# A change to a kernel

A Trainium2 kernel in raw Bass. Each change is traced through the code before it is run; then its result is given, and at the end why.

## The inputs

From the reference program:

~~~python
D_MODEL = 1024
BATCH = 1
SEQ = 1024
DEPTH = 2
DEC_BATCH = 8
DEC_SEQ = 4
PAST_LEN = 1024
PAGE_SIZE = 128
MIX_WIDTH = D_MODEL
HEAD_DIM = 64
RET_HEADS = 4
RET_V = MIX_WIDTH // 4 // RET_HEADS
RET_QK = RET_V // 2
RET_THETA = 10000.0
HG_HEADS = 4
HG_V = MIX_WIDTH // 4 // HG_HEADS
HG_K = HG_V
SWA_HD = HEAD_DIM
SWA_HEADS = (MIX_WIDTH // 2) // SWA_HD
SWA_KV = 2
SWA_GROUP = SWA_HEADS // SWA_KV
WINDOW = 128
SWA_BUF = WINDOW
ROT_DIM = SWA_HD // 4
ROPE_THETA = 500000.0
CHUNK = 128
D_FF = 4 * D_MODEL
ALPHA = (2.0 * DEPTH) ** 0.25
BETA = (8.0 * DEPTH) ** -0.25
LN_EPS = 1e-5
RMS_EPS = 1e-6
IN_SPLITS = (RET_HEADS * RET_QK, RET_HEADS * RET_QK, RET_HEADS * RET_V, RET_HEADS * RET_V,
             HG_HEADS * HG_K, HG_HEADS * HG_K, HG_HEADS * HG_V, HG_HEADS * HG_V,
             SWA_HEADS * SWA_HD, SWA_KV * SWA_HD, SWA_KV * SWA_HD)
V_PARTS = (2, 6, 10)
IN_COLS = sum(IN_SPLITS)
kernel_name = 'hymba_retention_hgrn2_swa_deepnorm_step'
def setup_inputs(seed: int = 0) -> dict:
    key = jax.random.key(seed)
    ks = jax.random.split(key, 20)
    nrm = jax.random.normal
    col_scale = jnp.concatenate([jnp.full((c,), BETA if i in V_PARTS else 1.0, jnp.float32)
                                 for i, c in enumerate(IN_SPLITS)])
    return {
        'x_prompt': nrm(ks[0], (BATCH, SEQ, D_MODEL), jnp.float32),
        'x_sample': nrm(ks[1], (DEC_BATCH, DEC_SEQ, D_MODEL), jnp.float32),
        'state_ret': 0.5 * nrm(ks[2], (DEPTH, DEC_BATCH, RET_HEADS, RET_QK, RET_V), jnp.float32),
        'state_hgrn': 0.5 * nrm(ks[3], (DEPTH, DEC_BATCH, HG_HEADS, HG_K, HG_V), jnp.float32),
        'cache_swa_k': nrm(ks[4], (DEPTH, DEC_BATCH, SWA_BUF, SWA_KV, SWA_HD), jnp.float32),
        'cache_swa_v': nrm(ks[5], (DEPTH, DEC_BATCH, SWA_BUF, SWA_KV, SWA_HD), jnp.float32),
        'w_in': nrm(ks[6], (DEPTH, D_MODEL, IN_COLS), jnp.float32) * (D_MODEL ** -0.5) * col_scale,
        'w_out': nrm(ks[7], (DEPTH, MIX_WIDTH, D_MODEL), jnp.float32) * (MIX_WIDTH ** -0.5) * BETA,
        'swa_sinks': 0.5 * nrm(ks[8], (DEPTH, SWA_HEADS), jnp.float32),
        'hg_lb_raw': 0.1 * nrm(ks[9], (DEPTH, HG_HEADS * HG_K), jnp.float32),
        'hg_norm_w': 1.0 + 0.1 * nrm(ks[10], (DEPTH, HG_V), jnp.float32),
        'ln_mix_g': 1.0 + 0.1 * nrm(ks[11], (DEPTH, D_MODEL), jnp.float32),
        'ln_mix_b': 0.1 * nrm(ks[12], (DEPTH, D_MODEL), jnp.float32),
        'w_up': nrm(ks[13], (DEPTH, D_MODEL, D_FF), jnp.float32) * (D_MODEL ** -0.5),
        'w_down': nrm(ks[14], (DEPTH, D_FF, D_MODEL), jnp.float32) * (D_FF ** -0.5) * BETA,
        'ln_ffn_g': 1.0 + 0.1 * nrm(ks[15], (DEPTH, D_MODEL), jnp.float32),
        'ln_ffn_b': 0.1 * nrm(ks[16], (DEPTH, D_MODEL), jnp.float32),
    }
def setup_inputs(seed=0):
    import zlib
    import numpy as np
    out = dict(_drawn_inputs(seed))
    spreads = {}
    factors = {'swa_sinks': 125.339, 'hg_norm_w': 3.218}
    for name, (base, spread) in spreads.items():
        noise = np.random.default_rng([zlib.crc32(name.encode()), seed]).standard_normal(out[name].shape)
        drawn = base * np.exp(spread * noise) if base else spread * noise
        out[name] = __import__('jax').numpy.asarray(drawn.astype(out[name].dtype))
    for name, factor in factors.items():
        out[name] = (out[name] * factor).astype(out[name].dtype)
    return out
~~~

## The kernel

This version passes the check below. Parts that the changes do not touch are left out, as marked.

~~~python
from contextlib import ExitStack
from typing import NamedTuple
import numpy as np
import concourse.bass as bass
from concourse import mybir
F32 = mybir.dt.float32
F32R = mybir.dt.float32r
I32 = mybir.dt.int32
F8 = mybir.dt.float8e4
ALU = mybir.AluOpType
ACT = mybir.ActivationFunctionType
AX = mybir.AxisListType.X
P = 128
DM = 1024
KT = DM // P
# ... lines 16 to 19 left out
TOK = SEQ + ROWS_S
CHUNKS = SEQ // P
TILES = CHUNKS + 1
# ... lines 23 to 36 left out
LATE_AT = EARLY * P
# ... lines 38 to 51 left out
HALVES = [64, 32, 16, 8, 4, 2, 1]
# ... lines 53 to 57 left out
LEVEL_AT = {4: (4, 0), 5: (4, 256), 6: (5, 0), 0: (5, 256), 1: (0, 0), 2: (0, 256), 3: (3, 256)}
# ... lines 59 to 67 left out
def shape_constants():
# ... lines 69 to 102 left out
    for i, half in enumerate(HALVES):
        blk, off = np.divmod(np.arange(64), half)
        lo = blk * 2 * half
        m = (p[:, None] >= lo[None]) & (p[:, None] < lo[None] + half)
        lev[:, 0, i] = m
        lev[:, 1, i] = m if half < NL else 0
# ... lines 109 to 120 left out
        self.sem, self.names, self.next = sem, names.split(), 0
# ... lines 122 to 125 left out
    def at(self, name, n):
        return n * len(self.names) + (self.names.index(name) + 2)
    def before(self, n):
        return n * len(self.names) + 1
class Chunk(NamedTuple):
    n: object
    w: object
    p: int
    t: object
# ... lines 135 to 140 stand in the diff
UNITS += [(2, f, c) for f in range(2) for c in range(TCH)]
UP_INDEX = {u: i for i, u in enumerate(UNITS)}
# ... lines 143 to 156 left out
    if (step, place) not in PLACES:
# ... lines 158 to 174 left out
DOWN_PRODUCTS = (Down((0, 0), None, (0, 0), None, 1), Down((1, 1), "S1", (0, 0), "T1", 1),
# ... lines 176 to 178 left out
DCH = 4
# ... lines 180 to 193 left out
def build(nc, A):
    ctx = ExitStack()
    with ctx:
        where = [16512]
        def place(name, shape, dt, at):
            n = 4
            for s in shape[1:]:
                n *= s
            assert at + n <= 229344, (name, at + n)
            return nc.alloc_sbuf_tensor_at(name, shape, dt, offset=at), at + n
# ... lines 204 to 236 left out
        X0 = sb.here[0]
# ... lines 238 to 250 left out
        D0 = X0 + 53376
# ... lines 252 to 276 left out
        s_keep, at = place("s_keep", [P, FBLOCKS, 512], F32, u0)
        t_keep, at = place("t_keep", [P, FBLOCKS, WIDTH], F32, at)
# ... lines 279 to 309 left out
        assert D0 == X0 + 53376 and X0 + 142592 <= XEND
        half_at = (69760, 78464)
        half_hi, half_lo, half_raw = ([[place(f"{name}{j}{s}", [P, DCH, w], dt, X0 + half_at[j] + 4 * DCH * w * part)[0]
                                        for s, (_, w) in enumerate(SIDES)] for j in range(2)]
                                      for name, dt, part in (("half_hi", F32R, 1), ("half_lo", F32R, 0), ("half_raw", F32, 0)))
        u_spare, _ = place("u_spare", [P, KT, TOK], F32, u0)
        def half(part, j, s):
            w = SIDES[s][1]
            if j < 2:
                return {"hi": half_hi, "lo": half_lo, "raw": half_raw}[part][j][s][:]
            return {"hi": u_lo, "lo": u_hi, "raw": u_spare}[part][:, :, 512:512 + w // 2]
        sb = region(X0 + 120960)
        xn0 = sb("xn0", [P, DM])
        sb = region(X0 + 125216)
        xin0 = sb("xin0", [P, DM])
        xn_mix = [xn0, sb("xn1", [P, DM])]
        ln_g = sb("ln_g", [P, DM])
        ln_b = sb("ln_b", [P, DM])
        assert sb.here[0] <= XEND
        sb = region(X0 + 104064)
        xn_ffn = [sb(f"xn_f{i}", [P, DM]) for i in range(2)]
        xn = [xn_mix, xn_ffn]
        lng = [ln_g, sb("ln_g_f", [P, DM])]
        lnb = [ln_b, sb("ln_b_f", [P, DM])]
        assert sb.here[0] <= X0 + 120960
        xin = [[xin0, place("xin1", [P, DM], F32, X0 + 98944)[0]],
               [place(f"xin{i}_f", [P, DM], F32, X0 + a)[0] for i, a in enumerate((49152, 138368))]]
        sb = region(D0)
# ... lines 338 to 345 left out
        wl_hi = [place(f"wl_hi{i}", [P, KT, GROUP_B], F32R, D0 + at)[0] for i, at in enumerate((0, 24576))]
        wl_lo = [place(f"wl_lo{i}", [P, KT, GROUP_B], F32R, D0 + at)[0] for i, at in enumerate((8192, 16384))]
        wl_raw = [place(f"wl_raw{i}", [P, KT, GROUP_B], F32, D0 + at)[0] for i, at in enumerate((8192, 16384))]
        l_flat = place("l_flat", [P, LATE_W], F32, D0 + 32768)[0]
        l_out = [place(f"l_out{i}", [P, 4 * P], F32, X0 + 127008 + 2048 * i)[0] for i in range(2)]
        at = D0 + 16384
        wo_hi = [place(f"wo_hi{i}", [P, KT, P], F32R, at + 8192 * i)[0] for i in range(2)]
# ... lines 353 to 360 stand in the diff
        hb1_at = sb.here[0]
        hb = [hb0, sb("hb1", [P, COLS - 512])]
        hv1_at = sb.here[0]
# ... lines 364 to 385 left out
        assert sb.here[0] <= D0
# ... lines 387 to 421 left out
        s0_r, at = place("s0_r", [P, NB, 64], F32, hb1_at)
        s0_h, at = place("s0_h", [P, 2, NB, 64], F32, at)
        spT, at = place("spT", [P, 2, P], F32, at)
        spN, at = place("spN", [P, 2, P], F32, at)
# ... lines 426 to 436 left out
        parts, _ = place("parts", [P, 512], F32, r_qx_at)
        assert p1 <= mc0 and sb.here[0] <= mc0, (p1, sb.here[0], mc0)
        ps = ctx.enter_context(nc.psum_tensor("ps", [P, 8, 512], F32))
# ... lines 440 to 446 left out
        x0_in = [sem(f"x0_in{t}") for t in range(TILES)]
# ... lines 448 to 457 left out
        sd = Steps(sem("split_dve"), "lo")
# ... lines 459 to 475 left out
        wo_in = [sem(f"wo_in{i}") for i in range(2)]
        wo_hi_done = sem("wo_hi_done")
        wo_lo_done = sem("wo_lo_done")
        out_ready = sem("out_ready")
        out_free = sem("out_free")
# ... lines 481 to 529 left out
        cd = Steps(sem("cat_dve"), "lo")
# ... lines 531 to 536 left out
        dpe = Steps(sem("decode_pe"), "ckT s T w o parts st_r")
        dd = Steps(sem("decode_dve"), "zx x0 x1 s mx m nm sk den rden p0 p1 T o0 o1 r hm h")
        da = Steps(sem("decode_act"), "ck e0 e1 sk T w o0 o1 parts")
# ... lines 540 to 556 left out
        def prompt_chunk(l, i, p):
            return Chunk(n=l * TILES + (i * 2 + p), w=l * CHUNKS + (i * 2 + p), p=p, t=i * 2 + p, rows=P,
                         loads=l * (5 - p) + (i + 1), prompt=True)
        def chunk_at(l, t):
            if not 0 <= t < TILES:
                return None
            return prompt_chunk(l, t // 2, t % 2) if t < CHUNKS else decode_chunk(l)
        def decode_chunk(l):
            return Chunk(n=l * TILES + CHUNKS, w=(l + 1) * CHUNKS, p=0, t=CHUNKS, rows=ROWS_S, loads=(l + 1) * 5,
# ... lines 566 to 570 left out
        def norm_no(l, which, t):
            return (2 * l + which) * TILES + pos(l, which, t)
# ... lines 573 to 577 left out
        def split_no(l, which, t):
            return TILES + norm_no(l, which, t)
# ... lines 580 to 582 left out
        def res_banks(l, which, t):
            if which:
                return 0 if l + 1 == DEPTH and pos(l, which, t) == TILES - 1 else 6
# ... lines 586 to 590 left out
        def stored(l, v):
            return 16 * (v // NHO + 1)
        def late_block(v):
# ... lines 594 to 599 stand in the diff
            return SEVENS * l + b - PLAIN
        def product_done(l, b, i, s):
            return UPS * l + len(UNITS) + 2 * NPROD * (b - PLAIN) + 2 * i + s + 1
# ... lines 603 to 654 left out
        def _(sp):
# ... lines 656 to 705 left out
            def load_x(l, which, t):
                n, p, rows = norm_no(l, which, t), pos(l, which, t) % 2, tile_rows(t)
                if pos(l, which, t) >= 2:
                    sp.wait_ge(nq.sem, nq.at("g", n - 2))
                    sp.wait_ge(na.sem, na.at("sq", n - 2))
                src = "x"
                if l or which:
                    src = "y"
                    before = (l, 0) if which else (l - 1, 1)
                    sp.wait_ge(y_out[pos(*before, t) % 2], y_stores(*before, t))
                sp.dma_start(xin[which][p][0:rows, :], A[src][t * P:t * P + rows, :]).then_inc(x_in[p], 16)
# ... lines 717 to 720 left out
            def load_ln(l, which):
                sp.dma_start(lng[which][:], A[("ln_mix_g", "ln_ffn_g")[which]][l:l + 1, :].broadcast_to([P, DM])).then_inc(ln_in, 16)
                sp.dma_start(lnb[which][:], A[("ln_mix_b", "ln_ffn_b")[which]][l:l + 1, :].broadcast_to([P, DM])).then_inc(ln_in, 16)
            def load_wo(l, s):
                n, j = 16 * l + s, s % KT
                cols = slice(j * P, (j + 1) * P)
                if s == 0:
                    sp.wait_ge(late_ready, UNITS_B * (l + 1))
# ... lines 729 to 740 stand in the diff
                if b == 2:
                    sp.wait_ge(wu_hi_done, 4 * l + 1)
# ... lines 743 to 775 left out
            def load_wd(l, n):
# ... lines 777 to 791 left out
                if j < 3:
                    sp.dma_start(wd_part("raw", j), src).then_inc(wd_in[j], 16)
# ... lines 794 to 879 left out
            def mix(l):
                first, n7 = l * TILES, l * TILES + CHUNKS - 1
                def next_h(t):
                    sp.wait_ge(rp.sem, rp.at("kc", first + t - 2))
                    sp.wait_ge(rv.sem, rv.at("v", first + t - 2))
                    sp.wait_ge(gg.sem, gg.at("s1", first + t - 2))
                    load_h(t, t % 2, tile_rows(t))
                def next_v(t):
                    sp.wait_ge(mpe.sem, mpe.at("st", first + t - 2))
# ... lines 889 to 948 left out
                load_x(l, 0, 0)
# ... lines 950 to 958 left out
                sp.wait_ge(rp.sem, rp.at("kc", l * TILES + CHUNKS))
                sp.wait_ge(rv.sem, rv.at("v", l * TILES + CHUNKS))
                for b in range(NB):
                    rows = slice(NL * b, NL * b + NL)
                    sp.dma_start(A["s_swa_k"][bass.ds(l, 1), b, WIN - NL:WIN, :], rot_k[rows, :, :])\
# ... lines 964 to 969 stand in the diff
                for pr in range(2):
                    sp.dma_start(A["s_state_hgrn"][bass.ds(l, 1), :, 2 * pr:2 * pr + 2, :, :]
                                 .rearrange("l b j k v -> (j k) (l b) v"), s0_h[:, pr, :, :]).then_inc(decode_out, 16)
            def attend_out(l):
                sp.wait_ge(phase_end, 4 * (2 * l + 2))
                sp.wait_ge(kv_out, (l + 1) * 32)
                sp.wait_ge(state_out, (l + 1) * 128)
# ... lines 977 to 985 stand in the diff
                load_wo(l, 13)
                load_x(l, 0, 3)
# ... lines 988 to 990 left out
                load_wo(l, 14)
                load_x(l, 0, 4)
                store_y(l, 0, 2)
                load_wo(l, 15)
                load_x(l, 0, 5)
# ... lines 996 to 998 left out
            def feed(l):
                load_x(l, 0, 6)
                load_x(l, 0, 7)
                store_y(l, 0, 4)
                store_y(l, 0, 5)
                load_x(l, 0, 8)
# ... lines 1005 to 1087 left out
            for t in range(4, TILES):
# ... lines 1089 to 1096 left out
        def _(pe):
# ... lines 1098 to 1108 left out
            def input_tile(t):
                pe.wait_ge(x0_in[t], 16)
                if t >= 2:
                    pe.wait_ge(sa.sem, sa.at("hi", t - 2))
                    pe.wait_ge(sd.sem, sd.at("lo", t - 2))
                split_tile(t, x0[t], tile_rows(t), 6 * (t % 2))
            def back(l, which, t):
                rows, banks = tile_rows(t), res_banks(l, which, t)
                n = norm_no(l, which, t)
                if which:
                    pe.wait_ge(down_free, piece_free(l, LAST - 1, 1 if t < 4 else 3))
                    if t in (0, 1):
                        pe.wait_ge(down_free, piece_free(l, LAST, 1))
                    elif 4 <= t < 7:
                        pe.wait_ge(down_free, piece_free(l, LAST, 3))
                elif t == 0:
                    pe.wait_ge(out_free, 24 * l + 8)
                elif t == 4:
                    pe.wait_ge(out_free, 24 * (l + 1))
                if banks == 0 and not which:
                    pe.wait_ge(sa.sem, sa.at("hi", split_no(l, which, 3)))
                    pe.wait_ge(sd.sem, sd.at("lo", split_no(l, which, 3)))
                elif banks and n:
                    pe.wait_ge(nd.sem, nd.at("res", n - (2 if t == 6 and not which else 1)))
                for k in range(KT):
                    last = transpose(ps[0:rows, banks + k // 4, (k % 4) * P:(k % 4 + 1) * P],
                                     acc(k, t * P, t * P + rows, which), P)
                last.then_inc(npe.step("T"), 1)
            def again(l, which, t):
                n, m, k = norm_no(l, which, t), split_no(l, which, t), pos(l, which, t)
                pe.wait_ge(nq.sem, nq.at("b", n))
                if k:
                    pe.wait_ge(sa.sem, sa.at("hi", m - 1))
                    pe.wait_ge(sd.sem, sd.at("lo", m - 1))
                elif which:
                    pe.wait_ge(down_free, piece_free(l, LAST - 1, 3))
                if which and k == len(SPLIT_AT):
                    pe.wait_ge(down_free, piece_free(l, LAST, 1))
                if t == 4 and not which:
                    pe.wait_ge(nd.sem, nd.at("res", n + 1))
                split_tile(m, xn[which][k % 2], tile_rows(t), split_banks(l, which, t))
            def proj_unit(l, G, j):
# ... lines 1151 to 1158 left out
                if G == 0:
                    m = split_no(l - 1, 1, t) if l else t
                    pe.wait_ge(sd.sem, sd.at("lo", m))
# ... lines 1162 to 1165 left out
                hi, lo = (wi_first_hi, wi_first_lo) if l and not G else (wi_hi[q], wi_lo[q])
# ... lines 1167 to 1173 left out
            def late_unit(l, v):
                (G, b), n = late_block(v), UNITS_B * l + v
                cols, tok = slice(b * P, b * P + P), slice(LATE_AT, TOK)
# ... lines 1177 to 1182 left out
                hi, lo = wl_hi[G % 2], wl_lo[G % 2]
# ... lines 1184 to 1218 left out
            def mix(l):
# ... lines 1220 to 1243 left out
                def heads_keys(c):
                    pe.wait_ge(gp.sem, gp.at("kst", c.n))
                    if not c.prompt:
                        pe.wait_ge(cd.sem, cd.before(c.n))
# ... lines 1248 to 1250 left out
                def heads_weights(c, f):
# ... lines 1252 to 1257 left out
                    for i in LEVEL_ORDER if c.prompt else (1, *DECODE_LEVELS):
                        bank, at = LEVEL_AT[i]
# ... lines 1260 to 1275 left out
                        if i == 3:
                            pe.wait_ge(cd.sem, cd.before(c.n))
# ... lines 1278 to 1363 left out
                def decode_heads_out(c):
# ... lines 1365 to 1377 left out
                    last.then_inc(dpe.step("parts"), 1)
# ... lines 1379 to 1385 left out
                    pe.wait_ge(da.sem, da.at("parts", l))
# ... lines 1387 to 1407 left out
                def window_weights(c, h, wave):
# ... lines 1409 to 1415 left out
                    for i, head in enumerate(WAVES[wave]):
                        for s in range(2):
                            e = 2 * i + s
                            bank = ((4, 5), (1, 3))["AB".index(wave)][e // 4]
# ... lines 1420 to 1465 left out
                def dense(step, place):
# ... lines 1467 to 1469 left out
                    for unit in out:
                        out_unit(l, unit, unit, slice(0, 512))
                def mix_step(step):
                    g, f, h = chunk_at(l, step + 1), chunk_at(l, step), chunk_at(l, step - 1)
                    if f:
                        front_transposes(f, chunk_at(l, step - 2))
# ... lines 1476 to 1481 stand in the diff
                        front_scores(f, h, "A")
                        front_ret(f, h)
# ... lines 1484 to 1503 left out
                    if step == 4:
                        late_turn(l, UNITS_B - 1)
# ... lines 1506 to 1511 stand in the diff
                dense(-1, "q")
                for step in range(TILES + 1):
# ... lines 1514 to 1530 stand in the diff
                last.then_inc(out_ready, 1)
            def attend_out(l):
# ... lines 1533 to 1547 stand in the diff
                if i in (0, 2, 12, 15):
                    pe.wait_ge(wu_hi_done, 4 * l + b + f + 1)
                    pe.wait_ge(wu_lo_done, 4 * l + b + f + 1)
                if b == 0 and f == 0:
                    pe.wait_ge(sd.sem, sd.at("lo", split_no(l, 0, (3, 5, 8)[c])))
                if i >= 3:
                    pe.wait_ge(up_free, len(UNITS) * l + i - 2)
                else:
                    pe.wait_ge(out_free, 24 * l + 22 + i)
                tok = slice(C0[c], C0[c] + CW[c])
                cols = slice(f * P, (f + 1) * P)
                hi, lo = (wu1_hi, wu1_lo) if b == 1 else (wu_hi, wu_lo)
                for k in range(KT):
                    last = three(ps[:, 3 + i % 3, 0:CW[c]], hi[:, k, cols], lo[:, k, cols],
# ... lines 1562 to 1569 left out
            def product(l, b, i, s):
# ... lines 1571 to 1578 left out
                if b == PLAIN and i < 4:
                    if i == 0:
                        pe.wait_ge(sa.sem, sa.at("hi", split_no(l, 0, 8)))
                        pe.wait_ge(sd.sem, sd.at("lo", split_no(l, 0, 8)))
# ... lines 1583 to 1593 left out
                for k in range(4):
                    hi, lo = token_part(tokens, k, s)
# ... lines 1596 to 1602 left out
            def down_group(l, g, e, weights, tokens, first, last):
# ... lines 1604 to 1606 left out
                for k in range(DCH):
                    hi, lo = tokens(k)
                    done = three(out, wd_tile("hi", weights, k, d), wd_tile("lo", weights, k, d), hi, lo,
# ... lines 1610 to 1633 left out
            def down_half(l, m, e):
# ... lines 1635 to 1642 left out
                if place == 0:
                    pe.wait_ge(down_free, piece_free(l, LAST - 1, g))
                    if l + 1 < DEPTH and s == 1:
                        pe.wait_ge(sa.sem, sa.at("hi", split_no(l, 1, LAST_ORDER[l][1 + e])))
                        pe.wait_ge(sd.sem, sd.at("lo", split_no(l, 1, LAST_ORDER[l][1 + e])))
                hi, lo = half("hi", m % 3, s), half("lo", m % 3, s)
# ... lines 1649 to 1725 left out
        def _(act):
# ... lines 1727 to 1729 left out
            copy = nc.scalar.copy
            def input_tile(t):
                rows, banks = tile_rows(t), 6 * (t % 2)
                act.wait_ge(spe.sem, spe.at("T", t))
                copy(u_hi[:, :, t * P:t * P + rows], both(ps[:, banks:banks + 2, :])[:, :, 0:rows]).then_inc(sa.step("hi"), 1)
# ... lines 1735 to 1752 left out
            def high(l, which, t):
                rows, banks = tile_rows(t), split_banks(l, which, t)
                act.wait_ge(spe.sem, spe.at("T", split_no(l, which, t)))
                copy(u_hi[:, :, t * P:t * P + rows], both(ps[:, banks:banks + 2, :])[:, :, 0:rows]).then_inc(sa.step("hi"), 1)
            def split_wi(l, G):
# ... lines 1758 to 1766 left out
                if l and not G:
                    copy(wi_first_hi[:], wi_first_raw[:]).then_inc(wi_hi_done, 1)
                elif n == 0:
                    copy(wi_hi[0][:, 0:4], wi_raw[:, 0:4]).then_inc(half_hi_done, 1)
                    copy(wi_hi[0][:, 4:8], wi_raw[:, 4:8]).then_inc(wi_hi_done, 1)
                else:
                    copy(wi_hi[q][:], wi_raw[:]).then_inc(wi_hi_done, 1)
            def store_unit(l, G, j):
# ... lines 1775 to 1778 left out
                copy(h_out[v % NHO][:], ps[:, 2 + v % 4, 0:GROUP]).then_inc(proj_free, 1)
            def split_late(l, G):
# ... lines 1781 to 1788 left out
                copy(wl_hi[G % 2][:], wl_raw[G % 2][:]).then_inc(wl_hi_done, 1)
            def flatten_late(l, v):
                n = UNITS_B * l + v
                act.wait_ge(late_ready, n + 1)
                copy(l_flat[:], ps[:, 6 + v % 2, 0:LATE_W]).then_inc(late_flat, 1)
            def rows_late(l, v):
# ... lines 1795 to 1799 left out
                copy(l_out[n % 2][0:ROWS_S, w:w + P], ps[0:ROWS_S, 6 + v % 2, w:w + P]).then_inc(late_free, 1)
# ... lines 1801 to 1836 left out
            def mix(l):
                def gates_sigmoid(c):
# ... lines 1839 to 1847 left out
                    copy(g_q[:], ps[:, 0, 256:512].rearrange("p (a b) -> p a b", a=2)).then_inc(gh.step("q"), 1)
# ... lines 1849 to 1858 left out
                def front_copies(c):
                    act.wait_ge(tpe.sem, tpe.at("r", c.n))
                    act.wait_ge(rd.sem, rd.at("qi", c.n))
                    copy(r_kT[:], ps[:, 1, P:2 * P]).then_inc(ga.step("kTr"), 1)
                    copy(s_kT[:, c.p, :], ps[:, 1, 2 * P:3 * P]).then_inc(ga.step("kTs"), 1)
                    act.wait_ge(tpe.sem, tpe.at("q", c.n))
                    copy(s_qT[:], ps[:, 2, :].rearrange("p (a b) -> p a b", a=4)).then_inc(ga.step("qT"), 1)
# ... lines 1866 to 1873 left out
                def heads_square(c):
                    rows = c.rows
                    if not c.prompt:
                        act.wait_ge(dpe.sem, dpe.at("parts", l))
                        copy(parts[:], ps[:, 1, :]).then_inc(da.step("parts"), 1)
# ... lines 1879 to 1898 left out
                def window_weights(c):
                    act.wait_ge(wpe.sem, wpe.at("TA", c.w))
                    copy(probT[:, 0].rearrange("p k g s c -> p k (g s c)"), ps[:, 4:6, :]).then_inc(wa.step("TA"), 1)
                    act.wait_ge(wpe.sem, wpe.at("TB", c.w))
                    for kv, name in enumerate(("TB0", "TB")):
                        copy(probT[:, 1, kv].rearrange("p g s c -> p (g s c)"), ps[:, 1 + 2 * kv, :]).then_inc(wa.step(name), 1)
# ... lines 1905 to 1908 left out
                def decode_keys(c):
                    act.wait_ge(dpe.sem, dpe.at("ckT", l))
                    copy(ckT[:], both(ps[:, 4:6, :])).then_inc(da.step("ck"), 1)
# ... lines 1912 to 1917 left out
                def decode_window(c):
# ... lines 1919 to 1924 left out
                    copy(s_prob[:, :, 0:P], ps[:, 5, 0:256].rearrange("p (a b) -> p a b", a=2)).then_inc(da.step("w"), 1)
                    act.wait_ge(dpe.sem, dpe.at("o", l))
                    for kv in range(2):
                        d = slice(64 * kv, 64 * kv + 64)
                        src = ps[d, 4, 0:256].rearrange("p (b kv g l) -> p kv g b l", b=NB, kv=2, g=4)[:, kv]
                        copy(u_hi[d, 4:8, SEQ:TOK].rearrange("p g (b l) -> p g b l", b=NB), src)\
                            .then_inc(da.step(f"o{kv}"), 1)
# ... lines 1932 to 1961 left out
                        window_exps(f, "A")
# ... lines 1963 to 2001 left out
                for step in range(TILES + 1):
                    mix_step(step)
            def split_wo(l, s):
                n, q = 16 * l + s, s % 2
                act.wait_ge(wo_in[q], 48 * (8 * l + s // 2 + 1))
# ... lines 2007 to 2017 stand in the diff
                if b == 2:
                    act.wait_ge(wu_in[0], 16 * (2 * l + 2))
                    act.wait_ge(up_ready, up_no(l, 0, 1, 2) + 1)
                    for f in range(2):
                        cols = slice(f * P, f * P + P)
                        copy(wu_hi[:, :, cols], wu_raw[:, :, cols]).then_inc(wu_hi_done, 1)
                    return
                hi, raw = ((wu_hi, wu_raw), (wu1_hi, wu1_raw))[b]
                act.wait_ge(wu_in[b], 16 * ((2 - b) * l + 1))
                copy(hi[:], raw[:]).then_inc(wu_hi_done, 1)
            def split_wd(l, n):
# ... lines 2029 to 2036 left out
                src = s_keep[:, DCH * c:DCH * c + DCH, :] if kind in ("S1", "S2") else wd_part("raw", j)
                copy(wd_part("hi", j), src).then_inc(wd_hi_done, 1)
            def hid_high(l, n):
# ... lines 2040 to 2048 left out
                copy(hid_hi[j][:], src).then_inc(hid_hi_done, 1)
            def half_high(l, m):
                s = LAST_SIDES[l][m // DCHUNKS]
                act.wait_ge(half_in[m % 3], half_landed(l, m))
                copy(half("hi", m % 3, s), half("raw", m % 3, s)).then_inc(hid_hi_done, 1)
            def first_down(l, g):
                act.wait_ge(down_ready, step_done(l, DCHUNKS - 1, g))
                copy(quarter_of(0, 0, g), piece_of(g)).then_inc(down_free, 1)
            def attend_out(l):
                act.wait_ge(state_out, (l + 1) * 128)
                act.wait_ge(kv_out, (l + 1) * 32)
                act.wait_ge(cache_out, (l + 1) * (16 * (2 + 2 * NB)))
# ... lines 2061 to 2070 stand in the diff
                        split_wu(l, j // 5)
            def rectify(l, b, f, c):
                n = up_no(l, b, f, c)
# ... lines 2074 to 2079 left out
            def side_high(l, s, m):
                act.wait_ge(tv[s].sem, tv[s].at(m.lower(), l))
                copy(t_hi[s][m][:], t_raw[s][m][:]).then_inc(ta[s].step(m), 1)
            def weight_high(l, b, i):
# ... lines 2084 to 2091 left out
                copy(wq_hi[m][:], w_quarter(m)).then_inc(wq_hi_done, 1)
            def first_product(l, b, s):
# ... lines 2094 to 2098 left out
                copy(v1[s][:], ps[:, bank_of(l, b, 0, s), 0:w]).then_inc(xa.step(f"v{s}"), 1)
# ... lines 2100 to 2200 left out
        def _(dve):
# ... lines 2202 to 2231 left out
            def input_tile(t):
# ... lines 2233 to 2235 left out
                v.tensor_tensor(u_lo[:, :, tok], both(ps[:, banks:banks + 2, :])[:, :, 0:rows], u_hi[:, :, tok],
                                ALU.subtract).then_inc(sd.step("lo"), 1)
# ... lines 2238 to 2246 left out
            def center(l, which, t):
# ... lines 2248 to 2251 left out
                if n >= 2:
                    before = y_stores(l, which, t) - 16
# ... lines 2254 to 2259 stand in the diff
            def norm(l, which, t):
                n, p, rs = norm_no(l, which, t), pos(l, which, t) % 2, slice(0, tile_rows(t))
                to = xn[which][p]
# ... lines 2263 to 2267 left out
            def low(l, which, t):
# ... lines 2269 to 2271 left out
                v.tensor_tensor(u_lo[:, :, tok], both(ps[:, banks:banks + 2, :])[:, :, 0:rows], u_hi[:, :, tok], ALU.subtract)\
                    .then_inc(sd.step("lo"), 1)
# ... lines 2274 to 2288 left out
            def project(l):
                if not l:
# ... lines 2291 to 2297 left out
                    for t in range(4, TILES):
# ... lines 2299 to 2319 left out
            def mix(l):
# ... lines 2321 to 2364 left out
                def heads_weights(c):
# ... lines 2366 to 2375 left out
                    for i in LEVEL_ORDER if c.prompt else DECODE_LEVELS:
                        half = HALVES[i]
# ... lines 2378 to 2380 left out
                        bank, at = LEVEL_AT[i]
# ... lines 2382 to 2390 left out
                def front_levels(c):
# ... lines 2392 to 2409 left out
                    for i in range(NLEV) if c.prompt else DECODE_LEVELS:
                        half = HALVES[i]
# ... lines 2412 to 2414 left out
                        v.tensor_tensor(to[:, :, half:], gb[:, :, half:], mid, ALU.subtract).then_inc(gd.step(f"ar{i}"), 1)
# ... lines 2416 to 2448 left out
                def decode_queries(c):
# ... lines 2450 to 2452 left out
                    for kv in range(2):
                        d = slice(64 * kv, 64 * kv + 64)
                        v.tensor_copy(qxs[d, :, kv, :, :],
                                      ps[d, 2, :].rearrange("p (g t) -> p g t", g=4)[:, :, 0:ROWS_S]
                                      .rearrange("p g (b l) -> p b g l", b=NB)).then_inc(dd.step(f"x{kv}"), 1)
# ... lines 2458 to 2534 left out
                def decode_window(c):
                    dve.wait_ge(dpe.sem, dpe.at("T", l))
                    v.tensor_copy(spT[:], ps[:, 4, 0:256].rearrange("p (a b) -> p a b", a=2)).then_inc(dd.step("T"), 1)
                    for kv in range(2):
                        d = slice(64 * kv, 64 * kv + 64)
                        dve.wait_ge(da.sem, da.at(f"o{kv}", l))
                        src = ps[d, 4, 0:256].rearrange("p (b kv g l) -> p kv g b l", b=NB, kv=2, g=4)[:, kv]
                        tok = (d, slice(4, 8), slice(SEQ, TOK))
                        v.tensor_tensor(u_lo[tok].rearrange("p g (b l) -> p g b l", b=NB), src,
                                        u_hi[tok].rearrange("p g (b l) -> p g b l", b=NB), ALU.subtract)\
                            .then_inc(dd.step(f"o{kv}"), 1)
# ... lines 2546 to 2550 left out
                def heads_low(c):
                    dve.wait_ge(ca.sem, ca.at("hi", c.n))
                    tok = slice(c.t * P, c.t * P + c.rows)
                    v.tensor_tensor(u_lo[:, 0:4, tok], ps[:, 3, :].rearrange("p (k c) -> p k c", c=P)[:, :, 0:c.rows],
                                    u_hi[:, 0:4, tok], ALU.subtract).then_inc(cd.step("lo"), 1)
# ... lines 2556 to 2636 left out
            def side_t1(l, s):
                S, raw, tmp = tv[s], t_raw[s]["T1"], t_tmp[s]["T1"]
                dve.wait_ge(sd.sem, sd.at("lo", split_no(l, 0, 8 if s else 3)))
# ... lines 2640 to 2643 left out
            def side_t2(l, s):
                S, raw = tv[s], t_raw[s]["T2"]
# ... lines 2646 to 2649 left out
            def side_t3(l, s):
                if s:
                    dve.wait_ge(y_out[0], y_stores(l, 0, 8))
                S, raw, tmp = tv[s], t_raw[s]["T3"], t_tmp[s]["T3"]
# ... lines 2654 to 2657 left out
            def side_t4(l, s):
                if s:
                    dve.wait_ge(y_out[1], y_stores(l, 0, 7))
                S, raw = tv[s], t_raw[s]["T4"]
# ... lines 2662 to 2716 left out
            def down_sums(l, n):
                (i, c), j = divmod(n, DCHUNKS), wd_buffer(n)
                ks = slice(DCH * c, DCH * c + DCH)
                kind, raw, keep = DOWN_PRODUCTS[i].w_sum, wd_raw[j][:], s_keep[:, ks, :]
# ... lines 2721 to 2734 left out
                kind, raw, keep = DOWN_PRODUCTS[i].h_sum, hid_raw[n % 3][:], t_keep[:, ks, :]
# ... lines 2736 to 2740 left out
                elif kind == "T2":
                    dve.wait_ge(hid_lo_done, hid_no(l, DCHUNKS * H_SUMS[0] + c))
                    v.tensor_tensor(keep, raw, keep, ALU.subtract).then_inc(hid_sum_done, 1)
                elif kind == "T4":
                    dve.wait_ge(hid_sum_done, hid_summed(l, DCHUNKS * H_SUMS[1] + c))
                    v.tensor_tensor(raw, raw, keep, ALU.subtract).then_inc(hid_sum_done, 1)
                elif kind == "T3":
                    dve.wait_ge(t_keep_in[c], 16 * (2 * l + 2))
                    v.tensor_tensor(raw, raw, keep, ALU.subtract).then_inc(hid_sum_done, 1)
# ... lines 2750 to 2757 left out
                v.tensor_tensor(half("lo", m % 3, s), half("raw", m % 3, s), half("hi", m % 3, s), ALU.subtract)\
# ... lines 2759 to 2919 left out
        def _(pool):
            g_ = nc.gpsimd
            for S in (rp, rv, gp, zp, dp):
                pool.sem_inc(S.sem, 1)
            def mix(l):
                def rotate(c):
# ... lines 2926 to 2940 left out
                    g_.tensor_tensor(rb[:, :, 0, :], xr[:, :, 1, :], sin, ALU.mult).then_inc(rp.step("rb0"), 1)
                    g_.tensor_tensor(rb[:, :, 1, :], xr[:, :, 0, :], sin, ALU.mult).then_inc(rp.step("rb1"), 1)
                    pool.wait_ge(rp.sem, rp.at("rb1", n))
                    g_.tensor_tensor(rr[:, :, 0, :], ra[:, :, 0, :], rb[:, :, 0, :], ALU.subtract).then_inc(rp.step("r0"), 1)
                    g_.tensor_tensor(rr[:, :, 1, :], ra[:, :, 1, :], rb[:, :, 1, :], ALU.add).then_inc(rp.step("r1"), 1)
# ... lines 2946 to 2952 left out
                    g_.tensor_tensor(rope_sb[:, :, 0, :], xs[:, :, 8:16], sin, ALU.mult).then_inc(rp.step("sb0"), 1)
                    g_.tensor_tensor(rope_sb[:, :, 1, :], xs[:, :, 0:8], sin, ALU.mult).then_inc(rp.step("sb1"), 1)
# ... lines 2955 to 2968 left out
                def values(c, h):
# ... lines 2970 to 2979 left out
                    g_.tensor_copy(s_v[:, p, :], x[:, SV:SV + P]).then_inc(rv.step("v"), 1)
                def levels(c, h):
                    n, p = c.n, c.p
                    pool.wait_ge(ga.sem, ga.at("ka", n))
                    g_.tensor_tensor(g_ka[:], g_k[:], g_ka[:], ALU.mult).then_inc(gp.step("kst"), 1)
# ... lines 2985 to 2991 left out
                    for i in LEVEL_ORDER if c.prompt else DECODE_LEVELS:
                        half = HALVES[i]
# ... lines 2994 to 3010 left out
                    g_.tensor_tensor(g_qe[:], g_q[:], g_eb[p][:], ALU.mult).then_inc(gp.step("qe"), 1)
# ... lines 3012 to 3016 left out
                def heads(c):
                    n, p, rows = c.n, c.p, c.rows
                    if not c.prompt:
                        bm = cst("bm").rearrange("p (b t) -> p b t", b=NB)
                        pool.wait_ge(dpe.sem, dpe.at("s", l))
                        g_.memset(qm_h[:], 0.0).then_inc(dp.step("zh"), 1)
# ... lines 3023 to 3032 left out
                        g_.memset(qm_r[:], 0.0).then_inc(dp.step("zr"), 1)
# ... lines 3034 to 3041 left out
                        g_.tensor_tensor(kdm[0:rows], r_kd[p][0:rows].rearrange("p a b -> p (a b)").unsqueeze(1)
# ... lines 3043 to 3045 left out
                        for j in range(2):
                            g_.tensor_tensor(ksm[0:rows, j], g_kt[0:rows, j, :].unsqueeze(1).broadcast_to([rows, NB, P]),
                                             tb, ALU.mult).then_inc(dp.step(f"ks{j}"), 1)
# ... lines 3049 to 3075 left out
                g_.memset(s_v[:, 1, :], 0.0).then_inc(zp.step("v"), 1)
                rotate(chunk_at(l, 0))
                for step in range(TILES + 1):
                    mix_step(step)
            def split_late(l, G):
                pool.wait_ge(wl_hi_done, GROUPS_B * l + G + 1)
                g_.tensor_tensor(wl_lo[G % 2][:], wl_raw[G % 2][:], wl_hi[G % 2][:], ALU.subtract)\
# ... lines 3083 to 3089 stand in the diff
                        cols = slice(f * P, f * P + P)
                        pool.wait_ge(wu_hi_done, 4 * l + 3 + f)
                        g_.tensor_tensor(wu_lo[:, :, cols], wu_raw[:, :, cols], wu_hi[:, :, cols], ALU.subtract)\
# ... lines 3093 to 3095 left out
                raw, hi, lo = ((wu_raw, wu_hi, wu_lo), (wu1_raw, wu1_hi, wu1_lo))[b]
                g_.tensor_tensor(lo[:], raw[:], hi[:], ALU.subtract).then_inc(wu_lo_done, 1)
            def weight_low(l, b, i):
                m = PRODUCTS[i][0]
                pool.wait_ge(wq_hi_done, NPROD * seven_no(l, b) + i + 1)
                g_.tensor_tensor(wq_lo[m][:], w_quarter(m), wq_hi[m][:], ALU.subtract).then_inc(wq_lo_done, 1)
            def split_wd(l, n):
                (i, c), j = divmod(n, DCHUNKS), wd_buffer(n)
                src = s_keep[:, DCH * c:DCH * c + DCH, :] if DOWN_PRODUCTS[i].w_sum in ("S1", "S2") else wd_part("raw", j)
                pool.wait_ge(wd_hi_done, wd_no(l, n))
                g_.tensor_tensor(wd_part("lo", j), src, wd_part("hi", j), ALU.subtract).then_inc(wd_lo_done, 1)
# ... lines 3107 to 3126 left out
INPUTS = ("state_ret", "state_hgrn", "w_in", "w_out", "hg_lb_raw", "hg_norm_w", "ln_mix_g", "ln_mix_b", "w_up",
# ... lines 3128 to 3139 left out
    arrays, A = {}, {}
# ... lines 3141 to 3143 left out
        A[name] = nc.dram_tensor(f"in_{name}", value.shape, mybir.dt.from_np(value.dtype), kind="ExternalInput").ap()
# ... lines 3145 to 3148 left out
        A[name] = nc.dram_tensor(f"out_{name}", shape, F32, kind="ExternalOutput").ap()
# ... lines 3150 to 3159 left out
~~~

## The check

Each version is built for the chip and then run in the instruction-level simulator with its race detector on. The run must end, and the outputs must be finite and agree with the reference within bounds. A version can fail by a data race, a semaphore race, a deadlock, NaN or inf, wrong values, a read of memory that it has not written, or a refusal by the build. The simulator fills memory that was never written with NaN and refuses most reads of bytes that still belong to an earlier tile.

## Change 1, to the kernel above

~~~diff
--- before.py
+++ after.py
@@ -135,6 +135,8 @@
     rows: int
     loads: object
     prompt: bool
+HALVES_O = [(0, 0), (1, 0), (0, 1), (1, 1)] + [(j, h) for j in range(2, DM // 128) for h in range(2)]
+OUT_NO = {jh: DM // 128 + i for i, jh in enumerate(HALVES_O)}
 UNITS = [(0, 0, 0), (0, 1, 0), (1, 0, 0), (1, 1, 0), (0, 0, 1), (0, 1, 1), (1, 0, 1), (1, 1, 1),
          (0, 0, 2), (0, 1, 2), (1, 0, 2), (1, 1, 2)]
 PLAIN = 3
@@ -353,8 +355,12 @@
         wo_lo = [place(f"wo_lo{i}", [P, KT, P], F32R, at + 8192 * i + 4096)[0] for i in range(2)]
         wo_in_lo = [place(f"wo_in_lo{i}", [P, KT, P], F32, at + 8192 * i + 4096)[0] for i in range(2)]
         wo_apart = [place("wo_raw0", [P, KT, P], F32, X0 + 49152)[0], place("wo_raw1", [P, KT, P], F32, D0 + 33280)[0]]
+        wo_ahead = [place(f"wo_ahead{i}", [P, KT // 2, P], F32, at)[0] for i, at in enumerate((X0 + 129312, D0 + 32768))]
         def wo_raw(s):
-            return wo_in_lo[s % 2] if s < KT + 2 else wo_apart[s % 2]
+            if s == KT + 2:
+                return [(wo_ahead[i][:], slice(4 * i, 4 * i + 4)) for i in range(2)]
+            raw = wo_in_lo[s % 2] if s < KT + 2 else wo_apart[s % 2]
+            return [(raw[:], slice(0, KT))]
         sb = region(X0)
         hb0 = sb("hb0", [P, COLS - 512])
         hv0 = sb("hv0", [P, 512])
@@ -594,6 +600,10 @@
             return v // LATE, v % LATE
         def late_stored(n):
             return 32 * (n // 2 + 1)
+        def out_bank(unit):
+            return 6 + unit % 2 if unit < KT + 2 else 3 + (unit + 2) % 3
+        def half_tok(half):
+            return slice(512 + 272 * half, 784 + 272 * half)
         def up_no(l, b, f, c):
             return UPS * l + UP_INDEX[b, f, c]
         def seven_no(l, b):
@@ -729,12 +739,14 @@
                 elif 2 <= s < KT + 2:
                     sp.wait_ge(out_ready, 24 * l + s - 1)
                 elif s >= KT + 2:
-                    sp.wait_ge(wo_hi_done, n - 1)
-                    sp.wait_ge(wo_lo_done, n - 1)
-                raw, S = wo_raw(s), wo_in[s % 2]
-                sp.dma_start(raw[:, 0:4, :], A["w_out"][l, 0:512, cols].rearrange("(k p) c -> p k c", p=P)).then_inc(S, 16)
+                    done = n if s == KT + 3 else n - 1
+                    sp.wait_ge(wo_hi_done, done)
+                    sp.wait_ge(wo_lo_done, done)
+                parts, S = wo_raw(s), wo_in[s % 2]
+                first, second = (parts[0][0][:, 0:4, :], parts[0][0][:, 4:8, :]) if len(parts) == 1 else (parts[0][0], parts[1][0])
+                sp.dma_start(first, A["w_out"][l, 0:512, cols].rearrange("(k p) c -> p k c", p=P)).then_inc(S, 16)
                 for kv in range(2):
-                    sp.dma_start(raw[64 * kv:64 * kv + 64, 4:8, :],
+                    sp.dma_start(second[64 * kv:64 * kv + 64, :, :],
                                  A["w_out"][l, 512 + 256 * kv:768 + 256 * kv, cols].rearrange("(g d) c -> d g c", d=64))\
                       .then_inc(S, 16)
             def load_wu(l, b):
@@ -964,6 +976,7 @@
                       .then_inc(cache_out, 16)
                     sp.dma_start(A["s_swa_v"][bass.ds(l, 1), b, WIN - NL:WIN, :], s_v[rows, 0, :])\
                       .then_inc(cache_out, 16)
+                load_wo(l, KT + 2)
                 sp.wait_ge(dd.sem, dd.at("h", l))
                 sp.dma_start(A["s_state_ret"][bass.ds(l, 1)].rearrange("l b h k v -> (h k) (l b) v"), s0_r[:])\
                   .then_inc(decode_out, 16)
@@ -977,9 +990,8 @@
                 sp.wait_ge(cache_out, (l + 1) * (16 * (2 + 2 * NB)))
                 load_ln(l, 0)
                 load_x(l, 0, 1)
-                load_wo(l, 10)
+                load_x(l, 0, 2)
                 load_wo(l, 11)
-                load_x(l, 0, 2)
                 load_wu(l, 0)
                 load_wo(l, 12)
                 store_y(l, 0, 0)
@@ -1476,6 +1488,8 @@
                     if h:
                         heads_keys(h)
                         heads_weights(h, f)
+                    if step == TILES:
+                        out_unit(l, KT, KT, half_tok(0))
                     dense(step, "a1")
                     dense(step, "a2")
                     if f and f.prompt:
@@ -1506,6 +1520,8 @@
                     if h:
                         if not h.prompt:
                             decode_states(h)
+                        if step == TILES:
+                            out_unit(l, KT + 1, KT + 1, half_tok(0))
                         heads_transposed(h, f)
                 dense(-1, "p")
                 gate_transposes(chunk_at(l, 0), None, None)
@@ -1514,17 +1530,18 @@
                     mix_step(step)
             def out_unit(l, s, unit, tok):
                 n, q = 24 * l + unit, s % 2
-                if unit == s or unit % 2 == 0:
-                    pe.wait_ge(wo_hi_done, 16 * l + s + 1)
-                    pe.wait_ge(wo_lo_done, 16 * l + s + 1)
+                pe.wait_ge(wo_hi_done, 16 * l + s + 1)
+                pe.wait_ge(wo_lo_done, 16 * l + s + 1)
                 if unit == 0:
                     pe.wait_ge(cd.sem, cd.at("lo", TILES * l + 3))
                     pe.wait_ge(late_free, UNITS_B * (l + 1))
-                elif 2 <= unit < KT:
+                elif unit == KT:
+                    pe.wait_ge(cd.sem, cd.at("lo", TILES * l + 6))
+                if 2 <= unit < KT + 2:
                     pe.wait_ge(out_free, n - 1)
-                elif unit >= KT + 3:
+                elif unit >= KT + 5:
                     pe.wait_ge(out_free, n - 2)
-                bank = 6 + unit % 2 if unit < KT else 3 + (unit + 1) % 3
+                bank = out_bank(unit)
                 for k in range(KT):
                     last = three(ps[:, bank, 0:tok.stop - tok.start], wo_hi[q][:, k, :], wo_lo[q][:, k, :],
                                  u_hi[:, k, tok], u_lo[:, k, tok], k == 0, k == KT - 1)
@@ -1533,15 +1550,15 @@
                 pe.wait_ge(cd.sem, cd.at("lo", TILES * l + CHUNKS))
                 for j in range(KT):
                     for half in range(2):
-                        if j == 0 and half:
+                        if j < 2 and half == 0:
+                            continue
+                        if j == 1:
                             pe.wait_ge(dd.sem, dd.at("h", l))
-                        out_unit(l, KT + j, KT + 2 * j + half, slice(512 + 272 * half, 784 + 272 * half))
-                        if half == 0 and 1 <= j < 4:
+                        out_unit(l, KT + j, OUT_NO[j, half], half_tok(half))
+                        if half and j < 4:
                             back(l, 0, j)
-                        elif half and j == 0:
-                            back(l, 0, 0)
-                    if 1 <= j < 5:
-                        again(l, 0, j - 1)
+                        elif half == 0 and 2 <= j < 6:
+                            again(l, 0, j - 2)
             def up_unit(l, b, f, c):
                 n = up_no(l, b, f, c)
                 i = n - UPS * l
@@ -2007,11 +2024,13 @@
                 if s == 0:
                     act.wait_ge(late_ready, UNITS_B * (l + 1))
                 elif s >= 2:
-                    unit = s - 2 if s - 2 < KT else KT + 2 * (s - 2 - KT) + 1
+                    unit = s - 2 if s - 2 < KT else OUT_NO[s - 2 - KT, 1]
                     act.wait_ge(out_ready, 24 * l + unit + 1)
-                copy(wo_hi[q][:], wo_raw(s)[:]).then_inc(wo_hi_done, 1)
+                for raw, ks in wo_raw(s):
+                    last = copy(wo_hi[q][:, ks, :], raw)
+                last.then_inc(wo_hi_done, 1)
             def collect_out(l, j, unit, tok):
-                bank = 6 + unit % 2 if unit < KT else 3 + (unit + 1) % 3
+                bank = out_bank(unit)
                 act.wait_ge(out_ready, 24 * l + unit + 1)
                 copy(acc(j, tok.start, tok.stop), ps[:, bank, 0:tok.stop - tok.start]).then_inc(out_free, 1)
             def split_wu(l, b):
@@ -2061,10 +2080,14 @@
                 for j in range(KT):
                     if 2 <= j < 6:
                         high(l, 0, j - 2)
-                    collect_out(l, j, KT + 2 * j, slice(512, 784))
+                    if j == 0:
+                        collect_out(l, 0, KT, half_tok(0))
+                        collect_out(l, 1, KT + 1, half_tok(0))
+                    elif j > 1:
+                        collect_out(l, j, OUT_NO[j, 0], half_tok(0))
+                    collect_out(l, j, OUT_NO[j, 1], half_tok(1))
                     if j < 4:
                         root(l, 0, j)
-                    collect_out(l, j, KT + 2 * j + 1, slice(784, 1056))
                     if j + 2 < KT:
                         split_wo(l, KT + j + 2)
                     if j in (2, 5):
@@ -2254,6 +2277,8 @@
                     dve.wait_ge(y_out[p], before)
                 if k >= 2 and (l + 1 < DEPTH or not which):
                     dve.wait_ge(spe.sem, spe.at("T", split_no(l, which, t) - 2))
+                if t == 1 and not which:
+                    dve.wait_ge(wo_lo_done, 16 * l + KT + 3)
                 dve.wait_ge(na.sem, na.at("mean", n))
                 v.scalar_tensor_tensor(out=xn[which][p][rs], in0=xin[which][p][rs], scalar=nmean[rs, p:p + 1],
                                        in1=lng[which][rs], op0=ALU.add, op1=ALU.mult).then_inc(nq.step("g"), 1)
@@ -3083,7 +3108,9 @@
                   .then_inc(wl_lo_done[G in LOW_DVE], 1)
             def split_wo(l, s):
                 pool.wait_ge(wo_hi_done, 16 * l + s + 1)
-                g_.tensor_tensor(wo_lo[s % 2][:], wo_raw(s)[:], wo_hi[s % 2][:], ALU.subtract).then_inc(wo_lo_done, 1)
+                for raw, ks in wo_raw(s):
+                    last = g_.tensor_tensor(wo_lo[s % 2][:, ks, :], raw, wo_hi[s % 2][:, ks, :], ALU.subtract)
+                last.then_inc(wo_lo_done, 1)
             def split_wu(l, b):
                 if b == 2:
                     for f in range(2):
~~~

### Trace

1. Hunks in order.
- `HALVES_O`/`OUT_NO`: units 8..23 are renumbered: (0,0)=8, (1,0)=9, (0,1)=10, (1,1)=11, (2,0)=12, (2,1)=13.
- `wo_ahead0/1`: 2048-byte SBUF halves at X0+129312 and D0+32768. `wo_raw(s)` becomes a list of parts.
- `out_bank`, `half_tok`: PSUM bank and token slice of an output unit.
- `load_wo`: wait count for s=11, two destinations. It moves s=10 into SP's decode stores and reorders `load_x(l, 0, 2)`.
- PE `mix_step`: units 8 and 9 run at step TILES.
- `out_unit`: waits on `wo_hi_done`, `cd`, `out_free`.
- PE `attend_out`: loop order, and where `back` and `again` come.
- ACT `split_wo`, `collect_out`, `attend_out`. DVE `center`: a `wo_lo_done` wait. Pool `split_wo`: loop over parts.

2. Space of `wo_ahead`. From X0+125216, `xin0` ends at 129312, and `xn1` is 129312..133408. So `wo_ahead0` (129312..131360) lies on `xn1`, and overlaps `l_out1` (129056..131104). Can DVE's write of `xn1` for t=1 overtake Pool's read? `dve.wait_ge(wo_lo_done, 16 * l + KT + 3)` asks for 11 splits, s=0..10, so Pool has read both halves by then, and ACT before Pool through `wo_hi_done`. Closed for `xn1`. `l_out1` is also overlapped by `xin0`, loaded earlier on SP; the lines that order its last stores are left out.

3. `wo_ahead1` is X0+86144..88192, and `wo_raw1` (s=11) is X0+86656..90752. Does s=11 land on an unread s=10? `done = n if s == KT + 3` gives 16l+11, so s=10 is split by both engines. `l_flat` shares D0+32768: the s=10 load needs `wo_hi_done` 16l+9, so s=8 was split, which needs unit 6's `out_ready`, and unit 0 had waited for `late_free` in full. Ordered.

4. Weight buffers. s=10 writes `wo_hi[0]`, last used with s=8 by units 8 and 10. ACT waits for `out_ready` 24l+OUT_NO[0,1]+1 = 24l+11, so both are finished. s=11: 24l+12, units 9 and 11 finished. s=15: j=5, `OUT_NO[5,1]`=19, wait 24l+20. `wo_lo` follows through `wo_hi_done`. The parts cover k 0..3 and 4..7 and the increment is on the last one; each engine runs its own queue in FIFO order. All three operands of Pool's subtraction are in SBUF, so they are legal.

5. Tokens. Unit 8 reads 512..783, chunks 4..6, and waits for `cd.at("lo", TILES * l + 6)`. Unit 10 reads 784..1055, decode tokens included, and now has only `cd` lo CHUNKS, while the `dd` h wait sits before unit 11. Are rows 4:8 of the decode tokens written? Decode `heads_square` waits for `dpe` "parts", and the step names put "T", "w", "o" before it; DVE's `decode_window` makes `spT` and then o0, o1 in one function. That suggests o0/o1 precede `heads_low` on DVE's FIFO, though the consuming PE lines are left out. No failure can be shown here.

6. Banks of the units by `out_bank`: unit 8 → 6, 9 → 7, 10 → 3+12%3 = 3, 11 → 4, 12 → 5, 13 → 3, 23 → 3+25%3 = 4. Unit 8 waits for `out_free` 24l+7 (units 0..6 collected, bank 6 free). Unit 9 waits for 24l+8 (bank 7 free). Unit 13 waits for 24l+11 (unit 10 collected). Bank 3 is ordered by `cd` lo, bank 4 by `dd` h. Reuse among units is sound.

7. Who else takes banks 6 and 7 after units 8 and 9? Formerly those units sat in banks 3 and 4; now their results stay in 6 and 7 until ACT's `attend_out` collects them. PE's next steps in `attend_out`, j=0: half 0 skipped, unit 10 in bank 3, then `back(l, 0, 0)`, which transposes into `res_banks(l, 0, 0)` and the bank after it.

8. Which banks is that? The return for `which`=0 is left out, but the waits fix it. `if banks == 0 and not which` waits for the split of tile 3, so tile 0 cannot have bank 0: its own `again` comes later and PE would wait on itself. That wait also shows tile 3 splitting in banks 0 and 1. Otherwise `elif banks and n` waits for the previous tile's `res`, one shared pair. `again` for t=4 waits for `res` of n+1, so tile 5's residual is in banks 0/1. A nonzero pair clear of the splits' 0/1 and of units' and up units' 3..5 can only start at 6, the value that `which` tiles also get. So `back(l, 0, 0)` writes banks 6 and 7.

9. Does anything hold `back(l, 0, 0)` until units 8 and 9 are collected? Its line is `pe.wait_ge(out_free, 24 * l + 8)`: units 0..7 only. The change does not raise it; 24l+10 would be the count including units 8 and 9. For l=0, n=0 and the `nd` wait is absent; for l=1 it names an earlier norm. Unit 10 is neither in `2 <= unit < KT + 2` nor `>= KT + 5`, so it adds no `out_free` wait. `cd` lo CHUNKS and `wo_hi_done` 16l+9 come from work before the collection.

10. On ACT, `collect_out(l, 0, KT, half_tok(0))` and unit 9's stand in `attend_out` behind `state_out`, `kv_out` and `cache_out`. It waits only for `out_ready` 24l+9 and 24l+10. So ACT's read of banks 6/7 and PE's transposes into 6/7 have no edge either way. The Trainium skill's PSUM page says that a TensorE write and a ScalarE read in one bank and quadrant are not arbitrated and must be guarded by semaphore. The transposes would also replace unit 8's columns 0..271 in bank 6 and unit 9's in bank 7.

11. Remaining places. `back` at j=2 and 3 waits for `nd` res of the tile before, which lies behind ACT's collections. `again` at j=2..5 takes tiles 0..3, after their `back`. No circular wait appears in the printed order, since PE needs nothing of ACT's `attend_out` before unit 13 or `back(l, 0, 1)`. What `dense` and `decode_states` put in 6/7 at step TILES is left out.

12. Weighing. `wo_ahead` and the weight splits are ordered. The unordered pair is `back(l, 0, 0)` writing banks 6/7 against ACT collecting units 8 and 9, missing on every schedule and in the first layer. A wrong value would only follow it, so the forecast is a data race on PSUM. The residual doubt is the inferred bank of `res_banks`.

Verdict before the run: it fails with a data race (chance of passing: 10 in 100).

### Result

The version failed with a data race.

~~~text
PsumBankConflict: PSUM bank conflict (core 0): Activation READ(ps) and the earlier PE WRITE(ps) both use PSUM bank 6, partitions 0-31, and nothing orders them: the earlier instruction is PE instruction #2668 and engine Activation is only synchronized with PE instructions through #2641.
Prior Instruction I-5107 :  PE Matmult out=[dt.float32@ps_set+3328:[[4096, 128], [1, 128]]] in=[dt.float32@ident_49_set:[[128, 128], [1, 128]], dt.float32@acc_a_74_set+1024:[[4096, 128], [1, 128]]] start_tensor_calc=True stop_tensor_calc=True is_transpose=True tile_size=(128, 128) tile_position=(0, 0) 
Current Instruction I-22254 : ACT TensorCopy wait:S[out_ready]>=9 out=[dt.float32@acc_b_75_set:[[4352, 128], [1, 272]]] in=[dt.float32@ps_set+3072:[[4096, 128], [1, 272]]]  update:S[out_free]++1
~~~

## Trying a fix

Step 9 found this. The message's PE #2668 is a transpose of `back(l, 0, 0)` into bank 6; ACT's read, waiting for `out_ready` 9, collects unit 8. The wait for `24 * l + 8` counts units 0..7; `24 * l + 10` also covers units 8 and 9, hence bank 7.

~~~diff
--- before.py
+++ after.py
@@ -1135,5 +1135,5 @@
                         pe.wait_ge(down_free, piece_free(l, LAST, 3))
                 elif t == 0:
-                    pe.wait_ge(out_free, 24 * l + 8)
+                    pe.wait_ge(out_free, 24 * l + 10)
                 elif t == 4:
                     pe.wait_ge(out_free, 24 * (l + 1))
~~~

ACT collects in unit order, so ten increments mean that banks 6 and 7 are both read out. No cycle appears: ACT collects units 8 and 9 from products finished in `mix`, and the printed waits before them need nothing from `back`. Later tiles follow through `nd`. What remains is a fault hidden behind this one, such as the new `wo_ahead` space against a left-out buffer or the moved order of `again`, which the first run did not reach. Chance of passing: 80 in 100.

The patched version passed the check.

The pass confirms that ten increments of `out_free` order both banks (not run on a chip). This cures the fault and keeps the change whole. It gives up one overlap: tile 0's first transposes can no longer run before ACT has collected units 8 and 9. The forecast says of `wo_ahead` "which the first run did not reach"; no printed line or message shows that. No other printed place needs mending.

## Why change 1 failed

The rule that decides the case: a transpose that overwrites results still needed in a PSUM bank has to be ordered after the copy of every one of them. Here only the `out_free` count gives that order, so it has to include every such unit. Before the change, units 8 and 9 went to banks 3 and 4, by `3 + (unit + 1) % 3`. Units 6 and 7 were then the last in banks 6 and 7, so a count of 8 was enough.

A chip could be harmed too (not run). The Trainium skill's PSUM page says that a TensorE write and a ScalarE read of one bank and quadrant at once raise `PSUM_COLLISION`, and that the read mostly gets wrong data.

The trace in hindsight. The forecast was right, and steps 9 and 10 decided it. Step 8 inferred banks 6 and 7 because the return of `res_banks` for `which` = 0 is left out; ps+3328 = 6·512 + 256 confirms bank 6. Steps 2 and 5 rest partly on left-out lines, for `l_out1`'s last stores and for the decode tokens that unit 10 reads. So does step 11, where it puts `nd` res behind ACT's collections. Step 11 also passes over unit 12, which PE issues before unit 13: it waits for the split of s=10, which ACT does in `attend_out` after collecting units 8, 9 and 10. That makes no cycle, since those collections need nothing from unit 12. The patched version's pass shows that the check finds no fault there.

To carry over. When a change issues matmul outputs earlier and leaves them in PSUM for a later copy, recount every semaphore wait that guards the next writer of those banks, including waits in functions that the diff does not touch.
